# A change to a kernel

A Trainium2 kernel in raw Bass. Each change is traced through the code before it is run; then its result is given, and at the end why.

## The inputs

From the reference program:

~~~python
D_MODEL = 1024
BATCH = 1
SEQ = 512
DEPTH = 2
DEC_BATCH = 8
DEC_SEQ = 4
PAST_LEN = 2048
PAGE_SIZE = 128
N_MIXERS = 2
N_ATTN_LAYERS = (DEPTH + 1) // 2
N_CONV_LAYERS = DEPTH // 2
HEAD_DIM = 64
N_HEADS = D_MODEL // HEAD_DIM
N_KV_HEADS = 4
GQA_GROUP = N_HEADS // N_KV_HEADS
WINDOW = 128
BLOCK = WINDOW
WIN_BUF = min(WINDOW, PAST_LEN)
CONV_WIDTH = 31
D_CONV = D_MODEL
N_GROUPS = 4
EXPERTS_PER_GROUP = 8
N_EXPERTS = N_GROUPS * EXPERTS_PER_GROUP
TOP_K_IN_GROUP = 2
D_EXPERT = D_MODEL // 4
EPS = 1e-6
NEG_INF = -1e30
kernel_name = 'hybrid_swa_sink_conformer_hmoe_step'
_drawn_inputs = setup_inputs
def setup_inputs(seed: int = 0) -> dict:
    key = jax.random.key(seed)
    ks = jax.random.split(key, 32)
    f32 = jnp.float32
    def nrm(k, shape, scale):
        return jax.random.normal(k, shape, f32) * scale
    qkv_out = (N_HEADS + 2 * N_KV_HEADS) * HEAD_DIM
    return {
        'x_prompt': nrm(ks[0], (BATCH, SEQ, D_MODEL), 1.0),
        'x_sample': nrm(ks[1], (DEC_BATCH, DEC_SEQ, D_MODEL), 1.0),
        'cache_k': nrm(ks[2], (N_ATTN_LAYERS, DEC_BATCH, WIN_BUF, N_KV_HEADS, HEAD_DIM), 1.0),
        'cache_v': nrm(ks[3], (N_ATTN_LAYERS, DEC_BATCH, WIN_BUF, N_KV_HEADS, HEAD_DIM), 1.0),
        'state_conv': nrm(ks[4], (N_CONV_LAYERS, DEC_BATCH, CONV_WIDTH - 1, D_CONV), 1.0),
        'w_qkv': nrm(ks[5], (N_ATTN_LAYERS, D_MODEL, qkv_out), D_MODEL ** -0.5),
        'w_o': nrm(ks[6], (N_ATTN_LAYERS, N_HEADS * HEAD_DIM, D_MODEL), (N_HEADS * HEAD_DIM) ** -0.5),
        'attn_sinks': nrm(ks[7], (N_ATTN_LAYERS, N_HEADS), 0.5),
        'w_pw1': nrm(ks[8], (N_CONV_LAYERS, D_MODEL, 2 * D_CONV), D_MODEL ** -0.5),
        'b_pw1': nrm(ks[9], (N_CONV_LAYERS, 2 * D_CONV), 0.02),
        'w_dw': nrm(ks[10], (N_CONV_LAYERS, CONV_WIDTH, D_CONV), CONV_WIDTH ** -0.5),
        'b_dw': nrm(ks[11], (N_CONV_LAYERS, D_CONV), 0.02),
        'conv_ln_g': 1.0 + nrm(ks[12], (N_CONV_LAYERS, D_CONV), 0.02),
        'conv_ln_b': nrm(ks[13], (N_CONV_LAYERS, D_CONV), 0.02),
        'w_pw2': nrm(ks[14], (N_CONV_LAYERS, D_CONV, D_MODEL), D_CONV ** -0.5),
        'b_pw2': nrm(ks[15], (N_CONV_LAYERS, D_MODEL), 0.02),
        'norm_mix_g': 1.0 + nrm(ks[16], (DEPTH, D_MODEL), 0.02),
        'norm_ffn_g': 1.0 + nrm(ks[17], (DEPTH, D_MODEL), 0.02),
        'w_group_router': nrm(ks[18], (DEPTH, D_MODEL, N_GROUPS), D_MODEL ** -0.5),
        'b_group_router': nrm(ks[19], (DEPTH, N_GROUPS), 0.01),
        'w_expert_router': nrm(ks[20], (DEPTH, D_MODEL, N_EXPERTS), D_MODEL ** -0.5),
        'b_expert_router': nrm(ks[21], (DEPTH, N_EXPERTS), 0.01),
        'w_gate': nrm(ks[22], (DEPTH, N_EXPERTS, D_MODEL, D_EXPERT), D_MODEL ** -0.5),
        'w_up': nrm(ks[23], (DEPTH, N_EXPERTS, D_MODEL, D_EXPERT), D_MODEL ** -0.5),
        'w_down': nrm(ks[24], (DEPTH, N_EXPERTS, D_EXPERT, D_MODEL), D_EXPERT ** -0.5),
        'final_norm_g': 1.0 + nrm(ks[25], (D_MODEL,), 0.02),
    }
def setup_inputs(seed=0):
    import zlib
    import numpy as np
    out = dict(_drawn_inputs(seed))
    spreads = {}
    factors = {}
    for name, (base, spread) in spreads.items():
        noise = np.random.default_rng([zlib.crc32(name.encode()), seed]).standard_normal(out[name].shape)
        drawn = base * np.exp(spread * noise) if base else spread * noise
        out[name] = jnp.asarray(drawn.astype(out[name].dtype))
    for name, factor in factors.items():
        out[name] = (out[name] * factor).astype(out[name].dtype)
    return out
~~~

## The kernel

This version passes the check below. Parts that the changes do not touch are left out, as marked.

~~~python
from contextlib import ExitStack
import numpy as np
import concourse.bass as bass
from concourse import mybir
from concourse.alu_op_type import AluOpType as ALU
F32 = mybir.dt.float32
F32R = mybir.dt.float32r
I32 = mybir.dt.int32
U32 = mybir.dt.uint32
ACT = mybir.ActivationFunctionType
AX_X = mybir.AxisListType.X
ds = bass.ds
P = 128
D = 1024
KT = D // P
NP, NB, NQ = 512, 8, 4
NS = NB * NQ
T = NP + NS
TH = T // 2
NT = 5
# ... lines 21 to 26 left out
UW = HIST + NP + NB * SEG
NG, EG, NE = 4, 8, 32
NR = NG + NE
# ... lines 30 to 38 left out
V_MIX, V_FFN, V_BA, V_BG, V_BDW, V_LNG, V_LNB, V_BPW2, V_DW = 0, 2, 4, 5, 6, 7, 8, 9, 10
NV = V_DW + CW
PE_TAPS = 3
ACT_TAPS = 8
END_TAPS = 10
def rows_of(t):
    return P if t < 4 else NS
class Steps:
    def __init__(self, eng, sem, start=0):
        self.eng, self.sem, self.start, self.n = eng, sem, start, 0
    def wait_before_last(self):
        self.eng.wait_ge(self.sem, self.start + self.n - 1)
    def done(self, ins):
        ins.then_inc(self.sem, 1)
        self.n += 1
    def wait(self):
        self.eng.wait_ge(self.sem, self.start + self.n)
    def link(self, ins):
        self.done(ins)
        self.wait()
# ... lines 59 to 63 left out
def hybrid_step(nc, x_prompt, x_sample, cache_k, cache_v, state_conv, w_qkv, w_o, attn_sinks,
# ... lines 65 to 72 left out
    def sem(name):
        in_use.append(nc.alloc_semaphore(name))
        return in_use[-1]
# ... lines 76 to 79 left out
    with ctx:
        ps = ctx.enter_context(nc.psum_tensor("ps", [P, 8, 512], F32))
        x_T = sb("x_T", [P, KT, T])
        at = {}
        at["h_T"] = nc.sbuf_base
        h_T = sb("h_T", [P, KT, T])
# ... lines 86 to 91 left out
        areaB = sb("areaB", [P, KT * UW])
# ... lines 93 to 95 left out
        ident = sb("ident", [P, P])
        ones = sb("ones", [P, P])
        before = sb("before", [P, P])
        slot_no = sb("slot_no", [P, P])
        chan = sb("chan", [P, KT, NV])
        w_route = sb("w_route", [P, KT, NG + NE])
        small = sb("small", [P, 160])
# ... lines 103 to 128 left out
        NK = WIN + NS
        s_bias = scratch[:, 6144:6144 + NB * NK].rearrange("p (b s) -> p b s", b=NB)
        s_q_new = scratch[:, 7424:7424 + KT * NS].rearrange("p (b k t) -> p b k t", b=NB, k=KT)
        s_pick, s_sink_col, s_row = scratch[0:H, 7680:7808], small[0:H, 32:33], small[:, 34:36]
        s_sink8 = small[:, 36:37]
        half = lambda a: a.rearrange("p (c t) -> p c t", c=2)
# ... lines 135 to 138 left out
        ring_down = lambda s: ring[:, s, 4096:6144].rearrange("p (k n) -> p k n", n=D)
        columns_landed = {}
        def columns(w, at):
            return w.rearrange("(k p) n -> p k n", p=P)[:, :, ds(at, P)]
        def first_columns(sp, name, w, at):
            columns_landed[name] = [nc.alloc_semaphore(f"{name}_weights_landed{s}") for s in range(2)]
            for s in range(2):
# ... lines 146 to 152 stand in the diff
        def load_down(sp, l, e, s):
            sp.dma_start(ring_down(s), w_down[l, e].rearrange("(k p) n -> p k n", p=P)).then_inc(down_landed[l][s], 16)
        w_v = areaB[:, 4352:6400].rearrange("p (k n) -> p k n", k=KT)
        qk_landed, v_landed = [sem(f"qk_weights_landed{s}") for s in range(2)], sem("v_weights_landed")
        w_q = w_qkv[0][:, 0:1024].rearrange("(k p) (m a i c) -> m a i p k c", p=P, m=2, a=2, i=G4)
        def load_queries(sp, j):
            for a in range(2):
                sp.dma_start(wring[:, j % 2, :, a * DH:(a + 1) * DH], w_q[j // 4, a, j % 4]).then_inc(qk_landed[j % 2], 16)
        def load_stage():
            x_in = areaS[:, :].rearrange("p (t d) -> p t d", t=NT)
            vals = areaA[0:NV, 0:D]
# ... lines 164 to 166 left out
            turned = sem("x_turned")
            copied = sem("x_copied")
            with nc.Block() as block:
                @block.sync
                def _(sp):
                    for t in range(NT):
                        src = x_prompt2[t * P:(t + 1) * P, :] if t < 4 else x_sample2
                        sp.dma_start(x_in[0:rows_of(t), t, :], src).then_inc(landed[t], 16)
# ... lines 175 to 183 left out
                def _(gp):
# ... lines 185 to 190 left out
                    c.wait()
# ... lines 192 to 196 left out
                def _(pe):
# ... lines 198 to 201 left out
                    mm.then_inc(turned, 1)
                    for t in range(NT):
# ... lines 204 to 210 left out
                        mm.then_inc(turned, 1)
                @block.vector
                def _(v):
                    v.wait_ge(turned, 1)
                    v.tensor_copy(chan[:, :, :].rearrange("p k n -> p (k n)"), ps[:, 7, 0:KT * NV]).then_inc(copied, 1)
                    for t in range(NT):
                        r, b = rows_of(t), 2 * (t % 3)
                        v.wait_ge(turned, t + 2)
                        v.tensor_copy(x_T[:, :, t * P:t * P + r],
                                      ps[:, b:b + 2, :].rearrange("p b (k t) -> p (b k) t", t=P)[:, :, 0:r]).then_inc(copied, 1)
        std, rstd = areaS[:, 0:T], areaS[:, T:2 * T]
        def norm_stage(name):
            sq = areaS[:, 2 * T:4 * T].rearrange("p (b t) -> p b t", b=2)
            squared, used, rooted = sem(name + "_squared"), sem(name + "_used"), sem(name + "_rooted")
            with nc.Block() as block:
                @block.scalar
                def _(act):
                    for k in range(KT):
                        if k >= 2:
                            act.wait_ge(used, k - 1)
                        nc.scalar.activation(sq[:, k % 2, :], x_T[:, k, :], ACT.Square).then_inc(squared, 1)
                    act.wait_ge(used, KT)
                    nc.scalar.activation(half(std), ps[:, 0:2, 0:TH], ACT.Sqrt, scale=1.0 / D,
                                         bias=eps_col).then_inc(rooted, 1)
                    act.wait_ge(rooted, 1)
# ... lines 236 to 243 left out
        def scale_rows(v, gain, inverted, scaled, between=None):
            v.reciprocal(rstd, std).then_inc(inverted, 1)
            if between is not None:
                between()
            v.wait_ge(inverted, 1)
            for k in range(KT):
                v.scalar_tensor_tensor(h_T[:, k, :], x_T[:, k, :], chan[:, k, gain:gain + 1], rstd,
                                       ALU.mult, ALU.mult).then_inc(scaled, 1)
# ... lines 252 to 259 left out
        class Columns:
# ... lines 261 to 266 left out
            def high(self, act, s, n):
                act.wait_ge(self.landed[s], self.step * n + self.step)
                after(act, self.projected[s], n)
                nc.scalar.activation(self.w[:, s, 0], wring[:, s], ACT.Copy).then_inc(self.high_ready[s], 1)
# ... lines 271 to 273 left out
            def x_high(self, source, k):
                nc.scalar.activation(self.x[0][:, k, :], source[:, k, :], ACT.Copy).then_inc(self.x_high_ready, 1)
# ... lines 276 to 289 left out
        def qkv_stage():
            cols = Columns("qk", w_halves_C, qkv_operand, qk_landed, 32)
            projected = cols.projected
            kept = [sem(f"qk_kept{s}") for s in range(2)]
            v_projected, v_kept = sem("v_projected"), sem("v_kept")
            inverted, scaled = sem("mix0_inverted"), sem("mix0_scaled")
# ... lines 296 to 426 left out
        def prompt_attention_stage():
# ... lines 428 to 443 left out
            turned = ps[:, 4:6, :].rearrange("p c (h s) -> p (c h) s", s=P)
# ... lines 445 to 452 left out
            with nc.Block() as block:
# ... lines 454 to 542 left out
                def _(act):
                    def exps(n, g):
# ... lines 545 to 548 left out
                        for j in range(G4):
                            h = G4 * g + j
                            e = nc.scalar.activation(probs[:, g % 2, j, keys], probs[:, g % 2, j, keys], ACT.Exp,
                                                     bias=nbias[:, h:h + 1], scale=0.125,
# ... lines 553 to 575 left out
                def _(v):
# ... lines 577 to 580 left out
                    def tops(n, g):
# ... lines 582 to 593 left out
                        v.tensor_scalar(nbias[:, hs], top[:, hs], -0.125, None, ALU.mult).then_inc(topped, 1)
# ... lines 595 to 600 left out
                    def keep_out(n):
                        v.wait_ge(o_turned, n + 1)
                        v.tensor_copy(o_T[:, :, ds(n * P, P)], turned).then_inc(o_kept, 1)
                    def attend(n, first, last):
# ... lines 605 to 619 left out
                        v.reciprocal(inv, total).then_inc(norm_step, 1)
# ... lines 621 to 627 left out
                        v.tensor_tensor(o_blk.rearrange("p (h d) -> p h d", h=H), mix.rearrange("p (h d) -> p h d", h=H),
                                        inv.unsqueeze(2).to_broadcast([P, H, DH]),
                                        ALU.mult).then_inc(normed, 1)
# ... lines 631 to 633 left out
        def sample_attention_stage():
# ... lines 635 to 643 left out
            turned, kept, mixed = sem("sample_turned"), sem("sample_kept"), sem("sample_mixed")
# ... lines 645 to 648 left out
            with nc.Block() as block:
# ... lines 650 to 665 left out
                def _(pe):
# ... lines 667 to 678 left out
                    mm.then_inc(turned, 1)
# ... lines 680 to 683 left out
                    pe.wait_ge(kept, 2)
# ... lines 685 to 699 left out
                def _(act):
                    act.wait_ge(shifted, 2)
                    nc.scalar.activation(probs, probs, ACT.Exp, scale=0.125).then_inc(exped, 1)
                    nc.scalar.activation(gap, gap, ACT.Exp, scale=0.125).then_inc(exped, 1)
                    act.wait_ge(turned, 1)
                    nc.scalar.activation(p_T.rearrange("p b r -> p (b r)"), ps[:, 0:2, :].rearrange("p c n -> p (c n)"),
                                         ACT.Copy).then_inc(kept, 1)
                @block.vector
                def _(v):
# ... lines 709 to 713 left out
                    s.wait()
                    s.link(v.tensor_reduce(top, probs, AX_X, ALU.max))
                    s.link(v.tensor_scalar(top, top, s_sink8, None, ALU.max))
                    v.tensor_tensor(probs, probs, top.unsqueeze(2).to_broadcast([P, NB, NK]), ALU.subtract).then_inc(shifted, 1)
                    v.tensor_scalar(gap, top, -1.0, s_sink8, ALU.mult, ALU.add).then_inc(shifted, 1)
# ... lines 719 to 722 left out
                    v.tensor_tensor(probs, probs, inv.unsqueeze(2).to_broadcast([P, NB, NK]), ALU.mult).then_inc(ready, 1)
                    v.wait_ge(turned, 1)
                    v.tensor_copy(pn_T.rearrange("p b r -> p (b r)"), ps[0:NS, 2:4, :].rearrange("p c n -> p (c n)")).then_inc(kept, 1)
                    v.wait_ge(k_turned, 1)
                    v.tensor_copy(k_out, ps[:, 5, 0:256]).then_inc(k_kept, 1)
                    v.tensor_copy(ks_out, ps[0:NS, 5, 256:512]).then_inc(k_kept, 1)
# ... lines 729 to 733 left out
                    for g in range(HKV):
                        for a in range(2):
                            first = 32 * g + 16 * (g // 2) + NQ * a
                            for i in range(2):
                                src = spread[DH * a:DH * a + DH, :, first + 8 * i:first + 8 * i + NQ]
                                dst = o_T[DH * a:DH * a + DH, 2 * g + i, NP:T].rearrange("p (b t) -> p b t", t=NQ)
                                v.tensor_copy(dst, src).then_inc(o_kept, 1)
                    v.wait_ge(o_kept, 16)
        ln_std = areaS[:, 2048 + 2 * T:2048 + 3 * T]
        def project_back_stage(name, w, w_halves, operand, norm, offset, l, rows_stored, stores):
            sq = areaB[:, 0:2 * T].rearrange("p (b t) -> p b t", b=2)
            gateup_landed[l] = [sem(f"gateup_landed{l}{s}") for s in range(RING)]
            down_landed[l] = [sem(f"down_landed{l}{s}") for s in range(RING)]
            cols = Columns(name, w_halves, back_operand, columns_landed[name], 16)
# ... lines 748 to 761 stand in the diff
                            sp.dma_start(wring[:, s], columns(w, (2 * n + s) * P)).then_inc(cols.landed[s], 16)
                    for s in range(RING):
                        load_gateup(sp, l, s, s)
                        load_down(sp, l, s, s)
                    sp.wait_ge(rows_stored, 16 * stores)
                @block.gpsimd
# ... lines 768 to 771 left out
                def _(pe):
                    def sums(k, s, first, last):
                        pe.wait_ge(squared, k + 1)
                        for c in range(2):
                            mm = pe.matmul(ps[:, 4 + c, 0:TH], ones[:, :], sq[:, s, c * TH:(c + 1) * TH],
# ... lines 777 to 791 left out
                def _(v):
                    if norm:
                        v.reciprocal(ln_std, ln_std).then_inc(inverted, 1)
                    if norm:
                        v.wait_ge(inverted, 1)
                    for k in range(KT):
                        if norm:
                            v.tensor_tensor(operand[:, k, :], operand[:, k, :], ln_std, ALU.mult).then_inc(scaled, 1)
                        if k < 2:
                            cols.low(v, k, 0)
                    def add(n, last):
                        for s in range(2):
                            v.wait_ge(cols.projected[s], n + 1)
                            xs = half(x_T[:, ds(2 * n + s, 1), :].rearrange("p k t -> p (k t)"))
                            off = 0.0 if offset is None else \
                                chan[:, ds(2 * n + s, 1), offset:offset + 1].rearrange("p k n -> p (k n)")
                            v.scalar_tensor_tensor(xs, ps[:, 2 * s:2 * s + 2, 0:TH], off, xs,
                                                   ALU.add, ALU.add).then_inc(added[s], 1)
                            if not last:
# ... lines 811 to 816 stand in the diff
                    for s in range(2):
                        cols.high(act, s, 0)
                    for k in range(KT):
                        if norm:
                            act.wait_ge(scaled, k + 1)
                            nc.scalar.activation(operand[:, k, :], operand[:, k, :], ACT.Silu,
                                                 scale=chan[:, k, V_LNG:V_LNG + 1], bias=chan[:, k, V_LNB:V_LNB + 1]).then_inc(out, 1)
                            act.wait_ge(out, k + 1)
                        cols.x_high(operand, k)
                    def square(n, first, last):
                        for s in range(2):
# ... lines 828 to 832 left out
                            nc.scalar.activation(sq[:, s, :], x_T[:, ds(2 * n + s, 1), :].rearrange("p k t -> p (k t)"),
# ... lines 834 to 838 left out
        def conv_stage():
# ... lines 840 to 847 left out
            inverted, scaled = sem("mix1_inverted"), sem("mix1_scaled")
# ... lines 849 to 865 left out
            with nc.Block() as block:
                @block.sync
                def _(sp):
                    sp.dma_start(conv_sample[0, :, 0:HIST - NQ], state_conv[0, :, NQ:HIST]).then_inc(stored, 16)
                    with sp.Fori(1, KT) as k:
# ... lines 871 to 873 left out
                        sp.dma_start(wring[:, 1], columns(w, k * P + D)).then_inc(landed[1], 16)
                    sp.wait_ge(stored, 16)
                @block.tensor
                def _(pe):
# ... lines 878 to 883 left out
                    def value(k, ready=None):
                        pe.wait_ge(landed[0], 16 * k + 16)
                        after(pe, u_done, 2 * k)
                        matmul_block(pe, 0, h_T, ready).then_inc(val_done, 1)
                    def gate(k):
                        pe.wait_ge(landed[1], 16 * k + 16)
                        after(pe, sig_done, k)
                        matmul_block(pe, 1, h_T).then_inc(gate_done, 1)
# ... lines 892 to 933 left out
                def _(act):
                    def diags(k, b):
                        for j in range(PE_TAPS):
                            d = nc.scalar.activation(diag[:, b, j, :], ident[:, :], ACT.Copy,
                                                     scale=chan[:, ds(k, 1), V_DW + j:V_DW + j + 1].rearrange("p k n -> p (k n)"))
                        d.then_inc(diag_ready, 1)
                    def sigmoid(k):
                        act.wait_ge(gate_done, k + 1)
                        after(act, u_done, 2 * k)
                        nc.scalar.activation(half(sig), ps[:, 2:4, 0:TH], ACT.Sigmoid,
                                             bias=chan[:, ds(k, 1), V_BG:V_BG + 1].rearrange("p k n -> p (k n)")).then_inc(sig_done, 1)
                    def multiply(k, first):
                        act.wait_ge(u_done, 2 * k + 2)
                        for m in range(ACT_TAPS):
# ... lines 948 to 951 left out
                            nc.scalar.activation(products[:, m % 4, :], shifted(k, PE_TAPS + m), ACT.Copy,
                                                 scale=col(k, V_DW + PE_TAPS + m)).then_inc(product_ready, 1)
# ... lines 954 to 965 left out
                    for j in range(END_TAPS):
                        at = V_DW + CW - END_TAPS + j
                        nc.scalar.activation(end_diag[:, j, :], ident[:, :], ACT.Copy, scale=chan[:, 7, at:at + 1]).then_inc(end_diag_ready, 1)
                    multiply(7, False)
                @block.vector
                def _(v):
# ... lines 972 to 993 left out
                    def taps(k, b, js, steps, own):
                        for j in js:
                            if j == VEC_FIRST:
                                o = v.tensor_scalar(acc2(b), shifted(k, j), col(k, V_DW + j), None, ALU.mult)
                            else:
                                a = (acc2, acc2 if own else acc)[(j - VEC_FIRST) % 2](b)
                                if own:
                                    steps.wait()
# ... lines 1002 to 1005 left out
                    def conv(k, b, last):
# ... lines 1007 to 1012 left out
                        steps.wait()
# ... lines 1014 to 1058 left out
        def layernorm_stage():
# ... lines 1060 to 1068 left out
            rooted = sem("ln_rooted")
            with nc.Block() as block:
# ... lines 1071 to 1085 left out
                def _(v):
                    v.tensor_copy(fresh_T.rearrange("p k (b t) -> p k b t", b=NB), u_seg[:, :, :, HIST:SEG]).then_inc(fresh_ready, 1)
                    for k in range(KT):
                        v.scalar_tensor_tensor(half(c_T[:, k, :]), ps[:, 0:2, 0:TH], -1.0 / D, half(c_T[:, k, :]),
                                               ALU.mult, ALU.add).then_inc(centred, 1)
                    v.wait_ge(u_turned, 1)
                    v.tensor_copy(tail, ps[0:HIST, 4:6, :].rearrange("p c n -> p (c n)")).then_inc(u_kept, 1)
                    v.tensor_copy(fresh, ps[0:NS, 6:8, :].rearrange("p c n -> p (c n)")).then_inc(u_kept, 1)
# ... lines 1094 to 1101 left out
                def _(act):
# ... lines 1103 to 1108 left out
                    nc.scalar.activation(half(ln_std), ps[:, 2:4, 0:TH], ACT.Sqrt, scale=1.0 / D, bias=eps_col).then_inc(rooted, 1)
                    act.wait_ge(rooted, 1)
# ... lines 1111 to 1115 left out
        logits = part(NT * (NG + NE)).rearrange("p (t e) -> p t e", t=NT)
# ... lines 1117 to 1131 left out
        hid_buf = areaB[:, 3072:3072 + 3 * F].rearrange("p (a f) -> p a f", a=3)
        gated, hid, hid_T = hid_buf[0:CAP, 0], hid_buf[0:CAP, 1], hid_buf[:, 2, 0:2 * CAP].rearrange("p (k r) -> p k r", k=2)
        def make_table(v, steps, match_ready, table_made, n):
# ... lines 1135 to 1138 left out
            number = ps[0:CAP, 3, 256:256 + NE]
            steps.link(v.tensor_scalar(far, number, 0.0, FAR, ALU.is_equal, ALU.mult))
            steps.link(v.scalar_tensor_tensor(pair_of, number, -1.0, far, ALU.add, ALU.add))
            steps.link(v.tensor_scalar(far, pair_of, float(T), -float(T), ALU.is_ge, ALU.mult))
            steps.link(v.tensor_tensor(tok_of, pair_of, far, ALU.add))
        TABLE_STEPS = 4
        def table_matmuls(pe, table_made):
            for c in range(2 * NT):
                mm = pe.matmul(ps[0:CAP, 3, 256:256 + NE], match[:, c, :], tagged[c // NT][:, c % NT, :],
# ... lines 1148 to 1171 stand in the diff
                @block.gpsimd
                def _(gp):
                    gp.iota(pair_no, [[T, 2], [P, NT]], base=1, channel_multiplier=1,
                            allow_small_or_imprecise_dtypes=True).then_inc(filled, 1)
                    gp.iota(g_rev, [[-1, NE]], base=NE, channel_multiplier=0,
                            allow_small_or_imprecise_dtypes=True).then_inc(filled, 1)
# ... lines 1178 to 1199 stand in the diff
                    for t in range(NT):
                        r = rows_of(t)
                        mm = pe.transpose(route_rows[0:r, t, :], logits_T[:, t * P:t * P + r], ident[0:NR, 0:NR])
                    mm.then_inc(logits_done, 1)
                    for t in range(1, NT):
                        turn(t)
                    pe.wait_ge(choice_ready, 1)
                    for t in range(NT):
                        out = rank_cols[:, t * NE:(t + 1) * NE]
                        for u in range(t + 1):
                            pe.matmul(out, (before if u == t else ones)[:, :], taken[:, u, :], start=(u == 0), stop=(u == t))
                    for u in range(NT):
                        mm = pe.matmul(count_cols, ones[:, :], taken[:, u, :], start=(u == 0), stop=(u == NT - 1))
# ... lines 1213 to 1215 left out
                @block.scalar
                def _(act):
                    nc.scalar.activation(half(std), ps[:, 4:6, 0:TH], ACT.Sqrt, scale=1.0 / D, bias=eps_col).then_inc(rooted, 1)
                    def keep(t):
                        r, b = rows_of(t), h_banks[t % 3]
                        act.wait_ge(turned, t + 1)
# ... lines 1222 to 1231 stand in the diff
                    nc.scalar.activation(g_exp, g_exp, ACT.Exp).then_inc(exped, 1)
                    nc.scalar.activation(tie, tie, ACT.Exp).then_inc(exped, 1)
                    keep(4)
                @block.vector
                def _(v):
# ... lines 1237 to 1251 stand in the diff
                    s.link(v.tensor_tensor(g_hot, g_hot, rev(NG), ALU.mult))
                    s.link(v.tensor_reduce(tie, g_hot, AX_X, ALU.max))
                    s.link(v.tensor_tensor(g_hot, g_hot, wide(tie, NG), ALU.is_equal))
                    s.link(v.tensor_tensor(g_exp, group, wide(g_top, NG), ALU.subtract))
                    by_group = lambda a: a.rearrange("p t (g e) -> p (t g) e", g=NG)
                    g_flat = g_hot.rearrange("p t g -> p (t g)").unsqueeze(2).to_broadcast([P, NT * NG, EG])
                    s.link(v.tensor_scalar(by_group(hot), g_flat, -1.0, -LOW, ALU.add, ALU.mult))
                    s.link(v.tensor_copy(taken, expert))
                    s.link(v.tensor_tensor(by_group(taken), by_group(taken), g_flat, ALU.mult))
                    s.link(v.tensor_tensor(taken, taken, hot, ALU.add))
                    for c, top in enumerate((e_top, e_next)):
                        s.link(v.tensor_reduce(top, taken, AX_X, ALU.max))
                        s.link(v.tensor_tensor(hot, taken, wide(top, NE), ALU.is_equal))
                        s.link(v.tensor_tensor(hot, hot, rev(NE), ALU.mult))
                        s.link(v.tensor_reduce(tie, hot, AX_X, ALU.max))
                        s.link(v.tensor_tensor(picked[c], hot, wide(tie, NE), ALU.is_equal))
# ... lines 1268 to 1272 left out
                    s.wait()
# ... lines 1274 to 1297 left out
        def expert_stage(l):
# ... lines 1299 to 1301 left out
            turned, turned_kept = sem(f"rows_turned{l}"), sem(f"rows_T_kept{l}")
# ... lines 1303 to 1359 left out
            with nc.Block() as block:
                @block.sync
                def _(sp):
# ... lines 1363 to 1376 left out
                    sp.wait_ge(down_split, NE - RING)
# ... lines 1378 to 1437 left out
                def _(act):
                    def turned_rows(x):
                        act.wait_ge(turned, x.e + 1)
                        keep_turned(act, x.s).then_inc(turned_kept, 1)
                    def hidden(x):
                        act.wait_ge(hid_turned, x.e + 1)
                        nc.scalar.activation(hid_halves[:, 0], turned_hid_T, ACT.Copy).then_inc(hid_high, 1)
                    def down_high_half(x):
                        act.wait_ge(down_landed[l][x.s], 16 * x.q + 16)
                        after(act, down_done, x.e)
                        nc.scalar.activation(down_halves[:, 0], ring_down(x.s), ACT.Copy).then_inc(down_high, 1)
                    def out(x):
                        act.wait_ge(down_done, x.e + 1)
                        after(act, scattered[x.s], 16 * x.q)
                        nc.scalar.activation(rows_out[0:CAP, x.s, 0:512], ps[0:CAP, 4, :], ACT.Copy).then_inc(out_kept, 1)
# ... lines 1453 to 1468 left out
                def _(v):
                    def out(x):
                        v.wait_ge(down_done, x.e + 1)
                        after(v, scattered[x.s], 16 * x.q)
                        v.tensor_copy(rows_out[0:CAP, x.s, 512:D], ps[0:CAP, 5, :]).then_inc(out_kept, 1)
# ... lines 1474 to 1479 left out
                    def step(x, first, final):
# ... lines 1481 to 1485 left out
                        v.tensor_tensor(hid, gated, ps[0:CAP, 2, F:2 * F], ALU.mult).then_inc(hid_ready, 1)
# ... lines 1487 to 1493 left out
        def overflow_stage(l, turn_rows, gate_and_up, turn_hidden, down, keep_turned, silu_gate, keep_hidden_T,
# ... lines 1495 to 1498 left out
            with nc.Block() as block:
# ... lines 1500 to 1531 left out
                def _(pe):
# ... lines 1533 to 1535 left out
                    def body(e, n, j):
                        pe.wait_ge(o["gathered"], 16 * n + 16)
                        turn_rows(pe, 0).then_inc(o["turned"], 1)
# ... lines 1539 to 1548 left out
                def _(act):
                    def body(e, n, j):
                        act.wait_ge(o["turned"], n + 1)
# ... lines 1552 to 1557 left out
                        nc.scalar.activation(rows_out[0:CAP, 0, 0:512], ps[0:CAP, 4, :], ACT.Copy).then_inc(o["out_kept"], 1)
                    over(act, body)
                @block.vector
                def _(v):
                    def table(j):
                        v.wait_ge(o["idle"], NE * j + 1)
# ... lines 1564 to 1567 left out
                    def body(e, n, j):
                        v.wait_ge(o["silued"], n + 1)
                        v.tensor_tensor(hid, gated, ps[0:CAP, 2, F:2 * F], ALU.mult).then_inc(o["hid_ready"], 1)
                        v.wait_ge(o["down_done"], n + 1)
                        v.tensor_copy(rows_out[0:CAP, 0, 512:D], ps[0:CAP, 5, :]).then_inc(o["out_kept"], 1)
                    over(v, body, table)
        def combine_stage(l):
            final = l == 1
            flat = ring[:, :, :].rearrange("p s n -> p (s n)")
            pairs = flat[:, 0:NT * 2 * D].rearrange("p (t c n) -> p t c n", t=NT, c=2)
# ... lines 1578 to 1584 stand in the diff
                by_choice = pair_rows.rearrange("(c t) n -> t c n", c=2)
                for t in range(NT):
                    r = rows_of(t)
                    sp.dma_start(pairs[0:r, t], by_choice[t * P:t * P + r]).then_inc(landed[t], 16)
            def to_stream():
                first_scaled, mixed = sem("first_scaled"), sem("pairs_mixed")
                turned, added = sem("mixed_turned"), sem("mixed_added")
                with nc.Block() as block:
                    @block.sync
                    def _(sp):
                        load_pairs(sp)
                        sp.dma_start(state_rows, state_conv[0].rearrange("(i b) r n -> (b r) i n", i=2)).then_inc(state_landed, 16)
                        first_columns(sp, "pw1", w_pw1[0], (0, D))
                    @block.scalar
                    def _(act):
                        for t in range(NT):
                            r = rows_of(t)
                            act.wait_ge(landed[t], 16)
                            nc.scalar.activation(x_rows[0:r, t, :], pairs[0:r, t, 0, :], ACT.Copy,
                                                 scale=weight[0:r, t:t + 1]).then_inc(first_scaled, 1)
                    @block.tensor
                    def _(pe):
                        for t in range(NT):
# ... lines 1608 to 1614 left out
                            mm.then_inc(turned, 1)
                    @block.vector
                    def _(v):
                        def mix(t):
                            r = rows_of(t)
                            v.wait_ge(first_scaled, t + 1)
                            v.scalar_tensor_tensor(x_rows[0:r, t, :], pairs[0:r, t, 1, :], weight[0:r, NT + t:NT + t + 1],
                                                   x_rows[0:r, t, :], ALU.mult, ALU.add).then_inc(mixed, 1)
                        def add(t):
                            r = rows_of(t)
                            v.wait_ge(turned, t + 1)
# ... lines 1626 to 1634 left out
            def to_outputs():
                turned, summed = sem("x_rows_turned"), sem("final_summed")
                first_added, squared, rooted, inverted = sem("first_added"), sem("final_squared"), sem("final_rooted"), sem("final_inverted")
                scaled, gain_landed, y_stored = sem("y_scaled"), sem("gain_landed"), sem("y_stored")
                y_ready = [sem(f"y_ready{t}") for t in range(NT)]
                on_pool = (1, 3)
                with nc.Block() as block:
# ... lines 1642 to 1652 left out
                    def _(pe):
                        for t in range(NT):
# ... lines 1655 to 1660 left out
                            mm.then_inc(turned, 1)
                    @block.gpsimd
                    def _(gp):
                        gp.dma_start(gain, final_norm_g.rearrange("(a n) -> a n", a=1).to_broadcast([P, D])).then_inc(gain_landed, 16)
                        gp.wait_ge(gain_landed, 16)
                        for n, t in enumerate(on_pool):
                            r = rows_of(t)
                            gp.wait_ge(scaled, n + 1)
                            gp.tensor_tensor(pairs[0:r, t, 1, :], pairs[0:r, t, 0, :], gain[0:r, :], ALU.mult).then_inc(y_ready[t], 1)
                    @block.scalar
                    def _(act):
                        def root(t):
                            r = rows_of(t)
                            act.wait_ge(summed, t + 1)
                            nc.scalar.activation(square[0:r, :], x_rows[0:r, t, :], ACT.Square,
                                                 accum_out=ssq[0:r, t:t + 1]).then_inc(squared, 1)
                            act.wait_ge(squared, t + 1)
                            nc.scalar.activation(rstd[0:r, t:t + 1], ssq[0:r, t:t + 1], ACT.Sqrt, scale=1.0 / D,
                                                 bias=eps_col[0:r]).then_inc(rooted, 1)
                        for t in range(NT):
                            root(t)
                            if t in on_pool:
                                act.wait_ge(inverted, t + 1)
                                r = rows_of(t)
                                nc.scalar.activation(pairs[0:r, t, 0, :], x_rows[0:r, t, :], ACT.Copy,
                                                     scale=rstd[0:r, t:t + 1]).then_inc(scaled, 1)
                    @block.vector
                    def _(v):
                        def add_up(t):
                            r = rows_of(t)
                            v.wait_ge(turned, t + 1)
                            v.wait_ge(landed[t], 16)
                            v.scalar_tensor_tensor(x_rows[0:r, t, :], pairs[0:r, t, 0, :], weight[0:r, t:t + 1],
                                                   banks(t)[0:r].rearrange("p c n -> p (c n)"), ALU.mult, ALU.add).then_inc(first_added, 1)
                            v.wait_ge(first_added, t + 1)
                            v.scalar_tensor_tensor(x_rows[0:r, t, :], pairs[0:r, t, 1, :], weight[0:r, NT + t:NT + t + 1],
                                                   x_rows[0:r, t, :], ALU.mult, ALU.add).then_inc(summed, 1)
                        def finish(t):
                            r = rows_of(t)
                            v.wait_ge(rooted, t + 1)
                            v.reciprocal(rstd[0:r, t:t + 1], rstd[0:r, t:t + 1]).then_inc(inverted, 1)
                            if t in on_pool:
                                return
                            v.wait_ge(inverted, t + 1)
                            v.wait_ge(gain_landed, 16)
                            v.scalar_tensor_tensor(pairs[0:r, t, 1, :], x_rows[0:r, t, :], rstd[0:r, t:t + 1], gain[0:r, :],
                                                   ALU.mult, ALU.mult).then_inc(y_ready[t], 1)
# ... lines 1708 to 1759 left out
~~~

## The check

Each version is built for the chip and then run in the instruction-level simulator with its race detector on. The run must end, and the outputs must be finite and agree with the reference within bounds. A version can fail by a data race, a semaphore race, a deadlock, NaN or inf, wrong values, a read of memory that it has not written, or a refusal by the build. The simulator fills memory that was never written with NaN and refuses most reads of bytes that still belong to an earlier tile.

## Change 1, to the kernel above

~~~diff
--- before.py
+++ after.py
@@ -146,7 +146,8 @@
                 sp.dma_start(wring[:, s], columns(w, at[s])).then_inc(columns_landed[name][s], 16)
         gateup_landed, down_landed = {}, {}
         route_landed = {}
-        b_col = small[0:NR, 80:81]
+        b_rows = small[:, 84:84 + NR]
+        route_scaled = {}
         def load_gateup(sp, l, e, s):
             sp.dma_start(ring_gate(s), w_gate[l, e].rearrange("(k p) f -> p k f", p=P)).then_inc(gateup_landed[l][s], 16)
             sp.dma_start(ring_up(s), w_up[l, e].rearrange("(k p) f -> p k f", p=P)).then_inc(gateup_landed[l][s], 16)
@@ -748,14 +749,14 @@
             added = [sem(f"{name}_added{s}") for s in range(2)]
             squared, summed = sem(f"{name}_squared"), sem(f"{name}_summed")
             inverted, scaled, out = sem(f"{name}_inverted"), sem(f"{name}_scaled"), sem(f"{name}_operand_ready")
-            route_landed[l] = sem(f"route_weights_landed{l}")
+            route_landed[l], route_scaled[l] = sem(f"route_weights_landed{l}"), sem(f"route_weights_scaled{l}")
             with nc.Block() as block:
                 @block.sync
                 def _(sp):
                     sp.dma_start(w_route[:, :, 0:NG], w_group_router[l].rearrange("(k p) g -> p k g", p=P)).then_inc(route_landed[l], 16)
                     sp.dma_start(w_route[:, :, NG:NR], w_expert_router[l].rearrange("(k p) g -> p k g", p=P)).then_inc(route_landed[l], 16)
-                    sp.dma_start(b_col[0:NG], b_group_router[l:l + 1, :].rearrange("l g -> g l")).then_inc(route_landed[l], 16)
-                    sp.dma_start(b_col[NG:NR], b_expert_router[l:l + 1, :].rearrange("l g -> g l")).then_inc(route_landed[l], 16)
+                    sp.dma_start(b_rows[:, 0:NG], b_group_router[l:l + 1, :].to_broadcast([P, NG])).then_inc(route_landed[l], 16)
+                    sp.dma_start(b_rows[:, NG:NR], b_expert_router[l:l + 1, :].to_broadcast([P, NE])).then_inc(route_landed[l], 16)
                     with sp.Fori(1, 4) as n:
                         for s in range(2):
                             sp.wait_ge(cols.ready[s], n)
@@ -811,6 +812,9 @@
                                 cols.low(v, s, n + 1)
                     with v.Fori(0, 3) as n:
                         add(n, False)
+                    v.wait_ge(route_landed[l], 64)
+                    v.tensor_tensor(w_route[:, :, :], w_route[:, :, :], chan[:, :, V_FFN + l:V_FFN + l + 1].to_broadcast([P, KT, NR]),
+                                    ALU.mult).then_inc(route_scaled[l], 1)
                     add(3, True)
                 @block.scalar
                 def _(act):
@@ -1148,24 +1152,29 @@
                                start=(c == 0), stop=(c == 2 * NT - 1))
             mm.then_inc(table_made, 1)
         def route_stage(l):
-            std, rstd = areaB[:, 0:T], areaB[:, T:2 * T]
+            std, gain_rows = areaB[:, 0:T], areaB[:, 1024:2048]
+            rstd = small[:, 124:124 + NT]
+            std_turned, inverted, gain_landed = sem(f"std_turned{l}"), sem(f"rstd_ready{l}"), sem(f"gain_rows_landed{l}")
+            h_scaled, h_ready = sem(f"h_rows_scaled{l}"), sem(f"h_rows_ready{l}")
             h_out = areaB[:, 2048:2048 + 3 * D].rearrange("p (b n) -> p b n", b=3)
             logits_T = areaB[0:NR, 5120:5120 + T]
-            rooted, scaled, logits_T_done, logits_T_kept = sem(f"rooted{l}"), sem(f"h_scaled{l}"), sem(f"logits_T_done{l}"), sem(f"logits_T_kept{l}")
-            logits_done, turned, kept = sem(f"logits_done{l}"), sem(f"h_turned{l}"), sem(f"h_kept{l}")
+            rooted, logits_T_done, logits_T_kept = sem(f"rooted{l}"), sem(f"logits_T_done{l}"), sem(f"logits_T_kept{l}")
+            logits_done, turned = sem(f"logits_done{l}"), sem(f"x_turned{l}")
             filled, step, exped = sem(f"route_filled{l}"), sem(f"route_step{l}"), sem(f"route_exped{l}")
             dif_ready, choice_ready, ranked = sem(f"route_dif_ready{l}"), sem(f"choice_ready{l}"), sem(f"ranked{l}")
             match_ready, table_made = sem(f"match_ready{l}"), sem(f"table_made{l}")
             h_stored = [sem(f"h_rows_stored{l}{b}") for b in range(3)]
             h_banks = (4, 6, 0)
+            std_cols = ps[:, 3, 300:300 + NT]
             route_rows = ps[:, 2, 0:NT * NR].rearrange("p (t e) -> p t e", t=NT)
             rank_cols, count_cols = ps[:, 3, 0:NT * NE], ps[:, 3, NT * NE:(NT + 1) * NE]
             with nc.Block() as block:
                 @block.sync
                 def _(sp):
+                    sp.dma_start(gain_rows, norm_ffn_g[l:l + 1, :].to_broadcast([P, D])).then_inc(gain_landed, 16)
                     for t in range(NT):
                         r = rows_of(t)
-                        sp.wait_ge(kept, t + 1)
+                        sp.wait_ge(h_ready, t + 1)
                         sp.dma_start(h_rows[t * P:t * P + r, :], h_out[0:r, t % 3, :]).then_inc(h_stored[t % 3], 16)
                     for b in range(3):
                         sp.wait_ge(h_stored[b], 16 * (2 if b < 2 else 1))
@@ -1178,22 +1187,31 @@
                     gp.memset(logits, 0.0).then_inc(filled, 1)
                     gp.memset(rows_in, 0.0).then_inc(filled, 1)
                     gp.wait_ge(filled, 4)
+                    gp.wait_ge(gain_landed, 16)
+                    for t in range(NT):
+                        r = rows_of(t)
+                        gp.wait_ge(h_scaled, t + 1)
+                        gp.tensor_tensor(h_out[0:r, t % 3, :], h_out[0:r, t % 3, :], gain_rows[0:r, :], ALU.mult).then_inc(h_ready, 1)
                 @block.tensor
                 def _(pe):
-                    pe.wait_ge(route_landed[l], 64)
+                    pe.wait_ge(route_scaled[l], 1)
                     for k in range(KT):
-                        pe.wait_ge(scaled, k + 1)
                         for c in range(2):
-                            mm = pe.matmul(ps[0:NR, c, 0:TH], w_route[:, k, :], h_T[:, k, c * TH:(c + 1) * TH],
+                            mm = pe.matmul(ps[0:NR, c, 0:TH], w_route[:, k, :], x_T[:, k, c * TH:(c + 1) * TH],
                                            start=(k == 0), stop=(k == KT - 1))
                     mm.then_inc(logits_T_done, 1)
+                    pe.wait_ge(rooted, 1)
+                    for t in range(NT):
+                        r = rows_of(t)
+                        mm = pe.matmul(std_cols[0:r, t:t + 1], std[0:1, t * P:t * P + r], ones[0:1, 0:1], start=True, stop=True)
+                    mm.then_inc(std_turned, 1)
                     def turn(t):
                         r, b = rows_of(t), h_banks[t % 3]
                         if t >= 3:
-                            pe.wait_ge(kept, t - 2)
+                            pe.wait_ge(h_scaled, t - 2)
                         for k in range(KT):
                             mm = pe.transpose(ps[0:r, b + k // 4, (k % 4) * P:(k % 4 + 1) * P],
-                                              h_T[:, k, t * P:t * P + r], ident[:, :])
+                                              x_T[:, k, t * P:t * P + r], ident[:, :])
                         mm.then_inc(turned, 1)
                     turn(0)
                     pe.wait_ge(logits_T_kept, 1)
@@ -1222,10 +1240,10 @@
                         if t >= 3:
                             act.wait_ge(h_stored[t % 3], 16)
                         nc.scalar.activation(h_out[0:r, t % 3, :], ps[0:r, b:b + 2, :].rearrange("p c n -> p (c n)"),
-                                             ACT.Copy).then_inc(kept, 1)
-                    act.wait_ge(route_landed[l], 64)
+                                             ACT.Copy, scale=rstd[0:r, t:t + 1]).then_inc(h_scaled, 1)
                     act.wait_ge(logits_T_done, 1)
-                    nc.scalar.activation(half(logits_T), ps[0:NR, 0:2, 0:TH], ACT.Identity, bias=b_col).then_inc(logits_T_kept, 1)
+                    nc.scalar.activation(half(logits_T), ps[0:NR, 0:2, 0:TH], ACT.Copy).then_inc(logits_T_kept, 1)
+                    act.wait_ge(inverted, 2)
                     for t in range(4):
                         keep(t)
                     act.wait_ge(dif_ready, 1)
@@ -1237,15 +1255,17 @@
                     s = Steps(v, step)
                     wide = lambda a, n: a.unsqueeze(2).to_broadcast([P, NT, n])
                     rev = lambda n: g_rev[:, NE - n:NE].unsqueeze(1).to_broadcast([P, NT, n])
-                    v.wait_ge(rooted, 1)
-                    s.link(v.reciprocal(rstd, std))
-                    for k in range(KT):
-                        v.scalar_tensor_tensor(h_T[:, k, :], x_T[:, k, :], chan[:, k, V_FFN + l:V_FFN + l + 1], rstd,
-                                               ALU.mult, ALU.mult).then_inc(scaled, 1)
+                    v.wait_ge(std_turned, 1)
+                    v.reciprocal(rstd[:, 0:4], std_cols[:, 0:4]).then_inc(inverted, 1)
+                    v.reciprocal(rstd[0:NS, 4:5], std_cols[0:NS, 4:5]).then_inc(inverted, 1)
+                    v.wait_ge(inverted, 2)
                     v.wait_ge(logits_done, 1)
                     v.wait_ge(filled, 3)
-                    s.done(v.tensor_copy(logits[:, 0:4, :], route_rows[:, 0:4, :]))
-                    s.link(v.tensor_copy(logits[0:NS, 4, :], route_rows[0:NS, 4, :]))
+                    for t in range(NT):
+                        r = rows_of(t)
+                        s.done(v.scalar_tensor_tensor(logits[0:r, t, :], route_rows[0:r, t, :], rstd[0:r, t:t + 1], b_rows[0:r, :],
+                                                      ALU.mult, ALU.add))
+                    s.wait()
                     group, expert = logits[:, :, 0:NG], logits[:, :, NG:NG + NE]
                     s.link(v.tensor_reduce(g_top, group, AX_X, ALU.max))
                     s.link(v.tensor_tensor(g_hot, group, wide(g_top, NG), ALU.is_equal))
@@ -1578,7 +1598,7 @@
             x_rows = flat[:, NT * 2 * D:NT * 3 * D].rearrange("p (t n) -> p t n", t=NT)
             gain = areaC[:, 0:D]
             square = areaC[:, D:2 * D]
-            ssq, rstd = small[:, 120:125], small[:, 125:130]
+            ssq, rstd = small[:, 140:145], small[:, 145:150]
             landed = [sem(f"pairs_landed{l}{t}") for t in range(NT)]
             banks = lambda t: ps[:, 2 * (t % 4):2 * (t % 4) + 2, :]
             def load_pairs(sp):
~~~

### Trace

1. Hunks in order.
 - Names: `b_col` (`small` column 80) becomes `b_rows = small[:, 84:84 + NR]`, columns 84 to 119. A dict `route_scaled` is added.
 - `project_back_stage`: a semaphore `route_scaled[l]` is added, and the two bias DMAs now broadcast to 128 partitions.
 - Vector in that stage: `w_route` is multiplied in place by the gain column of `chan` before `add(3, True)`.
 - `route_stage` names: `rstd` moves to `small` 124 to 128, `gain_rows` is `areaB` 1024 to 2047, and `std_cols` is bank 3, columns 300 to 304. `scaled` and `kept` go; `std_turned`, `inverted`, `gain_landed`, `h_scaled` and `h_ready` come.
 - SP: a gain DMA is added, and the row stores wait on `h_ready`.
 - Pool: five in-place multiplies of `h_out`.
 - PE: matmuls and transposes read `x_T`, and five one-column matmuls turn `std` into columns.
 - ACT: `keep` scales by `rstd`, and the logits copy loses its bias.
 - Vector: two reciprocals and five fused logits writes replace the scaling of `h_T`.
 - Combine: `ssq` and `rstd` move to `small` 140 to 149.

2. Is the algebra kept? The old logit was sum over k of w[k]·x[k]·g[k]·rstd, plus b. Now `w_route` holds w·g, the matmul gives sum(w·g·x), and `scalar_tensor_tensor(... route_rows ..., rstd[0:r, t:t + 1], b_rows[0:r, :], ALU.mult, ALU.add)` forms (row·rstd)+b, with rstd per token because tokens are now partitions. The row store becomes x·rstd on ACT, then ·gain on Pool. Both agree with the old quantities up to fp32 rounding. `b_rows` holds 4 group values and then 32 expert values, the order of `w_route` columns.

3. Weight scaling. SP issues four DMAs with `.then_inc(route_landed[l], 16)`, two for weights and two for biases, so the total is 64. Vector does `v.wait_ge(route_landed[l], 64)`, reachable only with all four landed. `chan[:, :, V_FFN + l:V_FFN + l + 1]` is [128, 8, 1], broadcast to [128, 8, 36], which matches `w_route`. For l = 0 and 1 the column is 2 or 3, below `V_BA` = 4. Could the in-place product be applied twice? The line stands after the `Fori(0, 3)` body and before `add(3, True)`, so it runs once per layer, and layer 1 reloads the weights. The four DMAs precede SP's loop, so this wait cannot hold up a producer of its own. PE waits on `route_scaled[l]` for 1, its only increment. Closed.

4. `std_cols`. ACT writes `std` for all partitions and increments `rooted`; PE has `pe.wait_ge(rooted, 1)`. Each matmul has lhsT [1, r] and rhs [1, 1], so the output is [r, 1]: std for each token t*128 onward. For t = 4, r = 32 and only partitions 0 to 31 of column 304 are written. Does Vector read unwritten PSUM? It reads `std_cols[:, 0:4]` in full and `std_cols[0:NS, 4:5]` only, so no. Each matmul has start and stop set. The Trainium skill's PSUM page says `first_mm` clears bits, not data, so columns 300 to 303 survive the later starts.

5. Bank 3 neighbours. `rank_cols` takes 0 to 159, `count_cols` 160 to 191, and the table 256 to 287, so 300 to 304 is disjoint. By time, Vector reads bank 3 after `std_turned`. PE's next bank 3 writes stand behind `pe.wait_ge(choice_ready, 1)`, raised by the choice work, which cannot begin until Vector's `v.wait_ge(inverted, 2)` has passed. Between them PE writes banks 4 to 7, 0, 1 and 2. No conflict.

6. Banks 4 and 5. ACT's Sqrt reads `ps[:, 4:6, 0:TH]`, and `turn(0)` writes those banks. The old order came through `scaled`, now removed. The new `pe.wait_ge(rooted, 1)` precedes `turn(0)`, and `rooted` is attached to that Sqrt. Closed. Banks 0 and 1: `turn(2)` follows `pe.wait_ge(logits_T_kept, 1)`, so ACT's copy has finished reading.

7. The `h_out` ring by hand.
 - t = 0: ACT writes slot 0, `h_scaled` = 1; Pool multiplies, `h_ready` = 1; SP stores, `h_stored[0]` reaches 16.
 - t = 2: slot 2, with `h_scaled` 3, `h_ready` 3 and `h_stored[2]` at 16.
 - t = 3: PE's `turn(3)` waits `h_scaled` 1, so bank 4 has been evacuated. ACT waits `h_stored[0]` at 16, a store issued after Pool's multiply, so slot 0 is free of Pool and SP.
 - t = 4: PE waits `h_scaled` 2, ACT waits `h_stored[1]`, and 32 rows go through each step.
 SP ends on 32, 32 and 16, as the counts give. Pool's operands are all SBUF, which it may access.

8. Is there a cycle? ACT: Sqrt, `logits_T_done`, copy, `inverted` 2, keeps 0 to 3, `dif_ready`. PE: logits matmuls, `rooted`, std columns, `turn(0)`, `logits_T_kept`, row transposes, `logits_done`, turns. Vector: `std_turned`, reciprocals, `logits_done`, `filled` 3. `keep(3)` needs Pool, which needs only its fills, the gain DMA and `h_scaled`. No engine waits for something behind its own later work. Closed.

9. Vector counts. Two reciprocals raise `inverted` to 2, and ACT and Vector both wait for 2. The five `s.done` calls make `s.n` = 5, and `s.wait()` waits on the counted value. Later waits follow `s.n` too. The fused write has one PSUM input, within the limit of one; its scalar and `b_rows` both start at partition 0. `logits` was cleared under `filled` 3, so rows 32 to 127 of tile 4 stay zero.

10. New space. `std` takes `areaB` 0 to 543, gain 1024 to 2047, `h_out` 2048 to 5119, `logits_T` 5120 to 5663: disjoint. The old `sq` reached 1087, but its readers are in the earlier block, and SP there waits on `rows_stored`. Do `small` 84 to 119, 124 to 128 and 140 to 149 meet other names? They do not meet each other, and 149 is below 160. The printed uses sit at 32 to 36. The definition of `eps_col` and other `small` slices is left out, as is what `part` carves, so this is only partly closed.

11. Who else needs the old results? `h_T` is no longer normalised here, and printed expert code works on gathered rows; the next mixer rebuilds `h_T` through `scale_rows`. `gain_rows` is written before Pool reads it (`gain_landed` 16), and `x_T` is complete from the previous block. Net new semaphores are one per projection and three per routing stage; the release of names is not printed.

12. Weighing. Each wait on a removed semaphore has a replacement: `scaled` by `rooted` and `route_scaled`, `kept` by `h_scaled` and `h_ready`. The riskiest access is `turn(0)` into banks that Sqrt reads, closed by `pe.wait_ge(rooted, 1)`. What remains is an unseen overlap in `small` or `areaB`, for which no printed line gives evidence. The forecast is a pass.

Verdict before the run: it passes the check (chance of passing: 85 in 100).

### Result

The version passed the check.

## Why change 1 passed

A near version failed with a data race:

~~~text
PsumBankConflict: PSUM bank conflict (core 0): DVE READ(ps) and the earlier PE WRITE(ps) both use PSUM bank 2, partitions 0-31, and nothing orders them: the earlier instruction is PE instruction #1512 and engine DVE is only synchronized with PE instructions through #1499.
Prior Instruction I-2457 :  PE Matmult out=[dt.float32@ps_set+1168:[[4096, 32], [1, 36]]] in=[dt.float32@ident_set:[[128, 36], [1, 36]], dt.float32@areaB_set+5632:[[6512, 36], [1, 32]]] start_tensor_calc=True stop_tensor_calc=True is_transpose=True tile_size=(64, 32) tile_position=(0, 0)  update:S[logits_done0]++1
[cut]
~~~

From that version to this one:

~~~diff
--- before.py
+++ after.py
@@ -1166,5 +1166,5 @@
             h_stored = [sem(f"h_rows_stored{l}{b}") for b in range(3)]
             h_banks = (4, 6, 0)
-            std_cols = ps[:, 2, NT * NR:NT * NR + NT]
+            std_cols = ps[:, 3, 300:300 + NT]
             route_rows = ps[:, 2, 0:NT * NR].rearrange("p (t e) -> p t e", t=NT)
             rank_cols, count_cols = ps[:, 3, 0:NT * NE], ps[:, 3, NT * NE:(NT + 1) * NE]
~~~

The fragile place is where the five std columns sit: `std_cols = ps[:, 3, 300:300 + NT]`. Vector reads them after `v.wait_ge(std_turned, 1)`, while PE runs on through `turn(0)` and then the `route_rows` transposes into bank 2. PE's wait there, `logits_T_kept`, is met by ACT's copy, which precedes `act.wait_ge(inverted, 2)`, so it says nothing about the reciprocals.

The near version had `ps[:, 2, NT * NR:NT * NR + NT]`, columns 180 to 184 of bank 2. Its message names PE #1512 with `update:S[logits_done0]++1`, the last of five transposes. Vector was synchronized through #1499, and 8 transposes of `turn(0)` plus 5 make 13. The output offset 1168 is 1024 + 4·36, bank 2. The Vector read is likely a reciprocal; the message does not name it. Disjoint columns do not help: the message counts bank and partitions, as does the Trainium skill's PSUM page.

In bank 3, PE's next printed writes, the rank matmuls, stand behind `pe.wait_ge(choice_ready, 1)`. Its increment is left out; it likely follows the choice work, which Vector starts after `v.wait_ge(inverted, 2)`.

The trace in hindsight. The forecast was right. Step 5 decided it: it kept the bank 3 reads apart from PE's later bank 3 writes and listed bank 2 among the banks written meanwhile, the bank where the near version failed. Step 12 ranked `turn(0)` as the riskiest access; the near run shows the bank of `std_cols` was at least as exposed.

Step 5 rests on the left-out increment of `choice_ready`, step 10 on unseen slices of `small` and of `part`, and step 11 on partly left-out users of `h_T`. The pass settles these doubts for the simulator, including the overlap question; nothing here was run on a chip.

To carry over. When a change adds a small PSUM result that another engine reads, check which later PE writes hit the same bank and partitions before that read is waited for, even at disjoint columns.
